# A change to a kernel

A Trainium2 kernel in Tile. Each change is traced through the code before it is run; then its result is given, and at the end why.

## The inputs

From the reference program:

~~~python
D_MODEL = 2048
BATCH = 1
SEQ = 256
DEPTH = 1
DEC_BATCH = 1
DEC_SEQ = 64
PAST_LEN = 128
CHUNK = 64
Q_BLOCK = 128
EPS = 1e-6
NEG = -1e30
N_BRANCH = 4
BRANCH_W = D_MODEL // 4
HEAD_D = 64
H_A = BRANCH_W // HEAD_D
H_B = BRANCH_W // HEAD_D
N_PREV_CHUNKS = 8
B_REACH = N_PREV_CHUNKS * CHUNK
REL_CLIP = 256
H_C = BRANCH_W // (2 * HEAD_D)
T5_BUCKETS = 32
T5_MAX_DIST = 512
H_D = BRANCH_W // HEAD_D
MLA_NOPE = 64
MLA_ROPE = 32
MLA_V = 64
Q_LORA = 3 * D_MODEL // 16
KV_LORA = D_MODEL // 16
ROPE_THETA = 10000.0
MLA_SCALE = (MLA_NOPE + MLA_ROPE) ** -0.5
IN_WIDTHS = (3 * BRANCH_W, 3 * BRANCH_W, 3 * BRANCH_W, Q_LORA + KV_LORA + MLA_ROPE,
             N_BRANCH * BRANCH_W, N_BRANCH * D_MODEL)
D_IN = sum(IN_WIDTHS)
SPLIT_POINTS = tuple(int(c) for c in np.cumsum(IN_WIDTHS)[:-1])
kernel_name = 'hybrid_streaming_encoder_step'
_first_inputs = setup_inputs
_narrow_inputs = setup_inputs
~~~

The reference program's inputs, by name, type and shape:

~~~text
x_prompt: float32 [1, 256, 2048]
x_sample: float32 [1, 64, 2048]
cache_sb_k: float32 [1, 1, 128, 8, 64]
cache_sb_v: float32 [1, 1, 128, 8, 64]
cache_band_k: float32 [1, 1, 128, 8, 64]
cache_band_v: float32 [1, 1, 128, 8, 64]
cache_diff_k: float32 [1, 1, 128, 4, 2, 64]
cache_diff_v: float32 [1, 1, 128, 4, 128]
cache_mla_ckv: float32 [1, 1, 128, 128]
cache_mla_krope: float32 [1, 1, 128, 32]
norm_pre: float32 [1, 2048]
norm_post: float32 [1, 2048]
w_in: float32 [1, 2048, 15392]
band_bias: float32 [1, 513, 8]
t5_table: float32 [32, 4]
diff_lambda: float32 [1, 4, 64]
diff_subln: float32 [1, 128]
mla_q_norm: float32 [1, 384]
mla_w_q_up: float32 [1, 384, 768]
mla_kv_norm: float32 [1, 128]
mla_w_kv_up: float32 [1, 128, 1024]
w_branch: float32 [1, 4, 512, 2048]
w_out: float32 [1, 2048, 2048]
~~~

## The kernel

This version passes the check below. Parts that the changes do not touch are left out, as marked.

~~~python
import math
from contextlib import ExitStack
import numpy as np
import concourse.bass as bass
import concourse.tile as tile
from concourse import mybir
from concourse._compat import with_exitstack
F32 = mybir.dt.float32
F32R = mybir.dt.float32r
AF = mybir.ActivationFunctionType
OP = mybir.AluOpType
AX = mybir.AxisListType
D = 2048
KC = D // 128
SP = 256
SS = 64
T = SP + SS
PAST = 128
EPS = 1e-6
NEG = -1e30
DIN = 15392
COL_A, COL_B, COL_C, COL_D, COL_G, COL_M = 0, 1536, 3072, 4608, 5152, 7200
MLA_SCALE = 96.0 ** -0.5
LAM_INIT = 0.8 - 0.6 * math.exp(-0.0)
NCP = 192
C_TRI, C_MD, C_MS, C_CS, C_OH = 0, 128, 384, 512, 832
NCE = 1216
def make_consts():
# ... lines 29 to 44 left out
    cq = np.concatenate([np.tile(cos, (8, 1)), np.tile(sin, (8, 1))], axis=1).astype(np.float32)
# ... lines 46 to 53 left out
def hybrid_streaming_kernel(ctx, tc, ins, outs):
    nc = tc.nc
    ctx.enter_context(tc.manual_schedule())
    PSUM = bass.MemoryType.PSUM
    def flat(ap, spec):
        return ap.rearrange(spec)
# ... lines 60 to 69 left out
    def rows(ap):
        names = "l b s" + "".join(" d%d" % i for i in range(len(ap.shape) - 3))
        tail = " ".join("d%d" % i for i in range(len(ap.shape) - 3))
        return ap.rearrange(f"{names} -> (l b s) ({tail})")
    O = {k: v if len(v.shape) == 2 else rows(v) for k, v in outs.items() if k not in ("xp", "xs")}
    CKT = {"A": ins["sb_k_t"], "B": ins["band_k_t"], "C": ins["diff_k_t"]}
    CV = {"A": rows(ins["cache_sb_v"]), "B": rows(ins["cache_band_v"]), "C": rows(ins["cache_diff_v"])}
    OUTK = {"A": "o_sb_k_t", "B": "o_band_k_t", "C": "o_diff_k_t"}
    OUTV = {"A": ("sb_v_p", "sb_v_s"), "B": ("band_v_p", "band_v_s"), "C": ("diff_v_p", "diff_v_s")}
    cpool = ctx.enter_context(tc.tile_pool(name="cpool", bufs=1))
    wpool = ctx.enter_context(tc.tile_pool(name="wpool", bufs=1))
    xpool = ctx.enter_context(tc.tile_pool(name="xpool", bufs=1))
    sgpool = ctx.enter_context(tc.tile_pool(name="sgpool", bufs=1))
    dpool = ctx.enter_context(tc.tile_pool(name="dpool", bufs=1, space=bass.MemoryType.DRAM))
    psm = ctx.enter_context(tc.tile_pool(name="psm", bufs=2, space=PSUM))
    psa = ctx.enter_context(tc.tile_pool(name="psa", bufs=4, space=PSUM))
    turn = [0]
    def new_pm():
        turn[0] ^= 1
        return psm.tile([128, 2, 512], F32, name="pm", tag=f"pm{turn[0]}", bufs=1)
    def spare_pm():
        return psm.tile([128, 2, 512], F32, name="sp", tag=f"pm{turn[0] ^ 1}", bufs=1)
    def att():
        return psa.tile([128, 512], F32, name="att", tag="att", bufs=4)
    ppool_ctx = ExitStack()
    ppool = ppool_ctx.enter_context(tc.tile_pool(name="ppool", bufs=1))
    xf = ppool.tile([128, KC, T + 1], F32, name="xf")
    xsq = ppool.tile([128, KC, T], F32, name="xsq")
    cp = cpool.tile([128, NCP], F32, name="cp")
    ident, sel = cp[:, 0:128], cp[:, 128:192]
    wkr = ppool.tile([128, KC, 32], F32, name="wkr")
    nrm = cpool.tile([128, 24], F32, name="nrm")
    npost = nrm[:, 0:16]
    def load_x(a, b, q=nc.sync, r=slice(0, 128)):
        q.dma_start(xf[r, a:b, :], ins["x_t"][r, a:b, :])
    eps = cpool.tile([128, 1], F32, name="eps")
    nc.gpsimd.memset(eps, EPS)
    warm = cpool.tile([128, 1], F32, name="warm")
    ones = cpool.tile([128, 128], F32, name="ones")
    nc.gpsimd.memset(ones, 1.0)
    spin = spare_pm()[:, 0]
    for _ in range(8):
        nc.tensor.matmul(spin[:, 0:128], ones, ones, start=True, stop=True)
    xhi = xpool.tile([128, KC, T], F32R, name="xhi", tag="xhi")
    xlo = xpool.tile([128, KC, T], F32R, name="xlo", tag="xlo")
    gate = xpool.tile([128, 4, 4, T], F32, name="gate", tag="gate")
    rstat = cpool.tile([128, 8], F32, name="rstat")
    rbc = cpool.tile([128, 2, T], F32, name="rbc")
    def rb(n, i=0, rows=slice(0, 128), cols=slice(0, T)):
        w = cols.stop - cols.start
        r = rbc[rows, i:i + 1, cols]
        return r[:, 0] if n == 1 else r.to_broadcast([rows.stop - rows.start, n, w])
    def scaled(out, ps, n, i=0, rows=slice(0, 128), cols=slice(0, T)):
        nc.vector.tensor_tensor(out, ps, rb(n, i, rows, cols), op=OP.mult)
    NRAW, NHL = 4, 4
    units = []
    def std_unit(src, kn, cols, mm, post=None):
        units.append(dict(src=src, kn=kn, cols=cols, mm=mm, post=post))
    def emit_load(u):
        load_part(nc.sync, u, 0, u["kn"])
    def load_part(q, u, k0, k1, c0=0, c1=None, r=slice(0, 128)):
        kn, c = u["kn"], u["cols"]
        if "raw" not in u:
            u["raw"] = wpool.tile([128, 1024], F32, name="raw", tag="raw", bufs=NRAW)
        raw = u["raw"][:, :kn * c].rearrange("p (k c) -> p k c", k=kn)
        src = u["src"].rearrange("(k p) c -> p k c", p=128)
        q.dma_start(raw[r, k0:k1, c0:c1], src[r, k0:k1, c0:c1])
    def hi_part(u, a, b):
        if "hi" not in u:
            u["hi"] = wpool.tile([128, 1024], F32R, name="whi", tag="whi", bufs=NHL)
            u["lo"] = wpool.tile([128, 1024], F32R, name="wlo", tag="wlo", bufs=NHL)
        nc.scalar.activation(u["hi"][:, a:b], u["raw"][:, a:b], AF.Copy)
    def lo_part(u, a, b):
        nc.vector.tensor_tensor(u["lo"][:, a:b], u["raw"][:, a:b], u["hi"][:, a:b].bitcast(F32), op=OP.subtract)
    def emit_split(u):
        n = u["kn"] * u["cols"]
        hi = wpool.tile([128, 1024], F32R, name="whi", tag="whi", bufs=NHL)
        raw = u["raw"][:, :n]
        lo = wpool.tile([128, 1024], F32R, name="wlo", tag="wlo", bufs=NHL)
        h, l = hi[:, :n], lo[:, :n]
        if u.get("perm"):
            raw = raw.rearrange("p (h t c) -> p t h c", t=2, c=64)
            h = h.rearrange("p (t h c) -> p t h c", t=2, c=64)
            l = l.rearrange("p (t h c) -> p t h c", t=2, c=64)
        nc.scalar.activation(h, raw, AF.Copy)
        nc.vector.tensor_tensor(l, raw, h.bitcast(F32), op=OP.subtract)
        u["hi"], u["lo"] = hi, lo
    def mm3(out, wh, wl, xh, xl, first, last):
        nc.tensor.matmul(out, wh, xh, start=first, stop=False)
        nc.tensor.matmul(out, wh, xl, start=False, stop=False)
        nc.tensor.matmul(out, wl, xh, start=False, stop=last)
    def group(wsrc, r0, c0, KN, xh, xl, post, x0=0, pers=4, cols=256):
        box = {}
        assert pers * cols == 1024
        def mk(j):
            def mm(u):
                if j == 0:
                    box["ps"] = new_pm()
                ps = box["ps"]
                h = u["hi"].rearrange("p (k c) -> p k c", c=cols)
                l = u["lo"].rearrange("p (k c) -> p k c", c=cols)
                for kk in range(pers):
                    k = j * pers + kk
                    for m in range(cols // 128):
                        mm3(ps[:, m, :T], h[:, kk, m * 128:(m + 1) * 128], l[:, kk, m * 128:(m + 1) * 128],
                            xh()[:, x0 + k, :], xl()[:, x0 + k, :], k == 0, k == KN - 1)
            return mm
        for j in range(KN // pers):
            last = j == KN // pers - 1
            std_unit(wsrc[r0 + j * pers * 128:r0 + (j + 1) * pers * 128, c0:c0 + cols], pers, cols, mk(j),
                     (lambda: post(box["ps"])) if last else None)
            units[-1]["left"] = KN // pers - 1 - j if j else 0
    XH, XL = (lambda: xhi), (lambda: xlo)
    def win(c0, post):
        group(w_in, 0, c0, KC, XH, XL, post)
    later = []
    slot = [0]
    def step(gens, active=None):
        for g in list(gens if active is None else gens[:active]):
            if g[1] > slot[0]:
                continue
            try:
                w = next(g[0])
                g[1] = slot[0] + (w or 1)
            except StopIteration:
                gens.remove(g)
    def spare_ok(most):
        return slot[0] >= len(units) or 0 < units[slot[0]].get("left", 0) <= most
    def pair(*gens):
        live = [dict(gen=g, due=0, bar=None) for g in gens]
# ... lines 200 to 221 left out
        def append(self, g):
            super().append([g, 0])
    light, heavy = Queue(), Queue()
    def defer(fn, n=2):
        later.append([slot[0] + n, fn])
    def run_background():
        for e in list(later):
            if e[0] <= slot[0]:
                later.remove(e)
                e[1]()
        step(light)
        if slot[0] >= M["last_q"]:
            step(heavy, 1)
    R = {}
    p1_ctx = ExitStack()
    def open_phase1():
        p1 = p1_ctx.enter_context(tc.tile_pool(name="p1", bufs=1))
        R["p1"] = p1
        ce = p1.tile([128, C_OH], F32, name="ce")
        nc.scalar.dma_start(ce, ins["ce"][:, 0:C_OH])
        oh = p1.tile([128, 384], F32, name="oh", tag="bp", bufs=2)
        nc.scalar.dma_start(oh, ins["ce"][:, C_OH:NCE])
        R["oh"] = oh
        R["ce"] = ce
        cq = p1.tile([128, 2, T], F32, name="cq", tag="vt", bufs=1)
        nc.scalar.dma_start(cq, ins["cq"].rearrange("p (o t) -> p o t", o=2))
        R["cq"] = cq
        R["trr"] = p1.tile([128, 256], F32R, name="trr")
        mdz = p1.tile([128, 256], F32, name="mdz")
        nc.gpsimd.memset(mdz, 0.0)
        nc.gpsimd.memset(mdz[0:64, 192:256], NEG)
        R["mdz"] = mdz
        sm = p1.tile([128, 64], F32, name="smallp")
        R["sm"] = sm
        nc.gpsimd.tensor_copy(sm[:, 0:5], nrm[:, 16:21])
        dl = ins["diff_lambda"].rearrange("l i d -> (l i d)")
        lv = p1.tile([128, 256], F32, name="lv", tag="lv")
        nc.scalar.dma_start(lv, bass.AP(tensor=dl.tensor, offset=dl.offset, ap=[[0, 128], [1, 256]]))
        R["lv"] = lv
        tab = p1.tile([128, 4], F32, name="tab")
        nc.gpsimd.memset(tab, 0.0)
        nc.scalar.dma_start(tab[0:32, :], ins["t5_table"])
        R["tab"] = tab
        scr = dpool.tile([128, 12, 384], F32, name="scr")
        R["scr"] = scr
        bb = ins["bb"]
        nc.scalar.dma_start(scr[:, 0:8, :], bass.AP(tensor=bb.tensor, offset=bb.offset,
                                                    ap=[[0, 128], [384, 8], [1, 384]]))
    def setup_small():
        yield 6
        sm, p1 = R["sm"], R["p1"]
        lv = R["lv"].rearrange("p (a b d) -> p a b d", a=2, b=2)
        pr = p1.tile([128, 2, 64], F32, name="lvp", tag="lvp")
        nc.vector.tensor_tensor(pr, lv[:, :, 0, :], lv[:, :, 1, :], op=OP.mult)
        nc.vector.tensor_reduce(sm[:, 8:10], pr, axis=AX.X, op=OP.add)
        nc.scalar.activation(sm[:, 10:12], sm[:, 8:10], AF.Exp)
        nc.vector.tensor_tensor(sm[:, 12:13], sm[:, 11:12], sm[:, 10:11], op=OP.subtract)
        nc.vector.tensor_scalar(sm[:, 13:14], sm[:, 12:13], -LAM_INIT, None, op0=OP.add)
        nc.vector.memset(sm[:, 14:15], 1.0)
        nc.vector.tensor_copy(sm[64:128, 14:15], sm[64:128, 13:14])
        nc.vector.tensor_scalar(sm[:, 15:16], sm[:, 4:5], 1.0 - LAM_INIT, None, op0=OP.mult)
        nc.scalar.activation(R["trr"][:, 0:128], R["ce"][:, C_TRI:C_TRI + 128], AF.Copy)
        nc.scalar.activation(R["trr"][:, 128:256], ones, AF.Copy)
        yield
        ps = att()
        nc.tensor.matmul(ps[0:4, :384], R["tab"], R["oh"], start=True, stop=True)
        t5 = p1.tile([4, 384], F32, name="t5", tag="t0", bufs=2)
        nc.vector.tensor_copy(t5, ps[0:4, :384])
        t5d = dpool.tile([4, 384], F32, name="t5d")
        nc.gpsimd.dma_start(t5d, t5)
        t = t5d[0]
        nc.gpsimd.dma_start(R["scr"][:, 8:12, :], bass.AP(tensor=t.tensor, offset=t.offset,
                                                          ap=[[0, 128], [384, 4], [1, 384]]))
    def toeplitz(dst, h, c0, n, r=128):
        s = R["scr"][0, h]
        nc.gpsimd.dma_start(dst, bass.AP(tensor=s.tensor, offset=s.offset + 127 + c0,
                                         ap=[[12 * 384 - 1, r], [1, n]]))
    def load_bias(heads):
        p1 = R["p1"]
        bp = p1.tile([128, 2, 256], F32, name="bp", tag="bp", bufs=2)
        bs = p1.tile([128, 192], F32, name="bs", tag="bs", bufs=2)
# ... lines 303 to 311 left out
    def copy_on(i, out, in_):
        if i % 2 == 0:
            nc.vector.tensor_copy(out, in_)
        else:
            nc.scalar.activation(out, in_, AF.Copy)
    def qblk(q, p):
        return q[:, p, 256:384]
    def softmax_front(S, SSp, bias, bsamp, scale, z, mx, st):
        for j in range(2):
            b = bias[j]
            nc.vector.tensor_tensor_reduce(z[:, j * 384:j * 384 + 128], S[j][:, 0:128], b[:, 128:256], scale, -3e38,
                                           OP.add, OP.max, mx[:, 2 * j:2 * j + 1])
            nc.vector.tensor_tensor_reduce(z[:, j * 384 + 128:j * 384 + 384], S[j][:, 128:384], b, scale, -3e38,
                                           OP.add, OP.max, mx[:, 2 * j + 1:2 * j + 2])
        SSp, zs = SSp
        nc.vector.tensor_tensor_reduce(zs, SSp, bsamp, scale, -3e38, OP.add, OP.max, mx[:, 4:5])
        nc.vector.tensor_scalar(mx[:, 5:10], mx[:, 0:5], -1.0, None, op0=OP.mult)
        for c, (a, b) in enumerate(BLK):
            nc.scalar.activation(z[:, a:b], z[:, a:b], AF.Exp, bias=mx[:, 5 + c:6 + c], accum_out=st[:, c:c + 1])
    BLK = ((0, 128), (128, 384), (384, 512), (512, 768), (768, 960))
    def pv64(z, v, vc, n, p):
        o = att()
        for blk, (a, b), first in ((0, (0, 256), True), (1, (128, 256), False), (2, (256, 320), True),
                                   (3, (256, 320), False)):
            for j in range(2):
                nc.tensor.matmul(o[64 * j:64 * j + 64, a:b], v[:, blk, vc + 64 * j:vc + 64 * j + 64], z[j][blk],
                                 start=first, stop=not first)
        put(n, p, o[:, :T])
    done = {}
    def put(n, m, o):
        if done.get(("g", n, m)):
            nc.vector.tensor_tensor(gate[:, n, m, :], o, gate[:, n, m, :], op=OP.mult)
        else:
            nc.scalar.activation(gate[:, n, m, :], o, AF.Copy)
        done[("o", n, m)] = True
    def gate_post(n, m0):
        def post(ps):
            s = R["p1"].tile([128, 2, T], F32, name="sg1", tag="vt", bufs=1)
# ... lines 350 to 367 left out
    def transposes_pt(z, p):
        p1 = R["p1"]
        zt = p1.tile([128, 1024], F32, name="zt", tag="t1", bufs=2)
# ... lines 371 to 374 left out
        else:
            tps = [att(), att()]
            ts = att()[:, 0:256].rearrange("p (a c) -> p a c", a=2)
        for j, tp in enumerate(tps):
            for b in range(3):
                nc.tensor.transpose(tp[:, b * 128:(b + 1) * 128], z[:, j * 384 + b * 128:j * 384 + (b + 1) * 128], ident)
        nc.tensor.transpose(ts[:, 0], z[:, 832:960], ident)
        nc.tensor.transpose(ts[:, 1], z[:, 768:896], ident)
        for j, tp in enumerate(tps):
            copy_on(j, zt[:, j * 384:(j + 1) * 384], tp[:, :384])
        copy_on(1, zt[:, 768:1024].rearrange("p (a c) -> p a c", a=2), ts)
        return zt
    def attn_softmax(kind, n, hf, p, q, k, v, bias_heads=None):
        p1 = R["p1"]
        if kind == "D":
            yield 2
        if bias_heads is not None:
            bp, bsamp = load_bias(bias_heads)
            bias = [bp[:, 0], bp[:, 1 if len(bias_heads) > 1 else 0]]
        else:
            bias = [R["mdz"]] * 2
            bsamp = R["mdz"][:, 0:192]
        z = p1.tile([128, 1024], F32, name="z", tag="t0", bufs=2)
        mx = p1.tile([128, 16], F32, name="mx", tag="mx", bufs=4)
        st = p1.tile([128, 16], F32, name="st", tag="st", bufs=4)
        yield 0, 1
        if p == 0:
            sp = spare_pm()
            S = [sp[:, 0], sp[:, 1]]
        else:
            S = [att(), att()]
        if kind == "D":
            for j in range(2):
                qh = q[:, 2 * p + j, :]
                nc.tensor.matmul(S[j][:, 0:128], qh[:, 0:128], k[:, j, 0:128], start=True, stop=True)
                nc.tensor.matmul(S[j][:, 128:384], qh[:, 128:256], k[:, j, 0:256], start=True, stop=True)
            scale = MLA_SCALE
        else:
            for a, n_k in ((0, 128), (128, 256)):
                for j in range(2):
                    r = slice(64 * j, 64 * j + 64)
                    nc.tensor.matmul(S[j][:, a:a + n_k], q[r, p, a:a + 128], k[r, p, 0:n_k], start=True, stop=True)
            scale = 1.0
        yield 0, 0
# ... lines 419 to 455 left out
        zt = p1.tile([128, 1024], F32, name="zt", tag="t1", bufs=2)
# ... lines 457 to 471 left out
        oc = p1.tile([128, 2, T], F32, name="oc", tag="t2", bufs=2)
# ... lines 473 to 479 left out
    def rnorm(r, sq, n):
        ps = att()
        nc.tensor.matmul(ps[:, :T], ones, sq, start=True, stop=True)
        nc.scalar.activation(r, ps[:, :T], AF.Sqrt, bias=eps, scale=1.0 / n)
        nc.vector.reciprocal(r, r)
    def rnorm_front(sq, n):
        ps = att()
        rs = R["p1"].tile([128, 8], F32, name="rs", tag="rs", bufs=4)
        for t, a in enumerate((0, 128, 192)):
            nc.tensor.matmul(ps[:, 2 * t:2 * t + 2], sq[:, a:a + 128], ones[:, 0:2], start=True, stop=True)
        nc.scalar.activation(rs[:, 0:6], ps[:, 0:6], AF.Sqrt, bias=eps, scale=1.0 / n)
        nc.vector.reciprocal(rs[:, 0:6], rs[:, 0:6])
        return rs
    def rnorm_back(rs):
        ps = att()
        for t, a in enumerate((0, 128, 192)):
            nc.tensor.transpose(ps[:, a:a + 128], rs[:, 2 * t:2 * t + 1].to_broadcast([128, 128]), ident)
        return ps[:, :T]
    def attn_stick(n, hf, p, q, k, v):
        p1 = R["p1"]
        t0 = p1.tile([128, 1024], F32, name="a0", tag="t0", bufs=2)
        t1 = p1.tile([128, 1024], F32, name="a1", tag="t1", bufs=2)
        t2 = p1.tile([128, 1024], F32, name="a2", tag="t2", bufs=2)
        yield 0, 1
        if p == 0:
            sp = spare_pm()
            S = [sp[:, 0], sp[:, 1], sp[:, :, 384:512]]
        else:
            S = [att(), att(), None]
        for kb, a, b in ((0, 0, 256), (128, 256, 384)):
            for j in range(2):
                r = slice(64 * j, 64 * j + 64)
                nc.tensor.matmul(S[j][:, a:b], k[r, p, kb:kb + 128], q[r, p, kb:256], start=True, stop=True)
        yield 0, 0
        if p:
            S[2] = att()[:, 0:256].rearrange("p (a c) -> p a c", a=2)
        nc.tensor.matmul(S[2][:, 0], k[:, p, 256:384], qblk(q, p), start=True, stop=True)
        nc.tensor.matmul(S[2][:, 1], k[:, p, 320:448], qblk(q, p), start=True, stop=True)
        def into(t):
            pr = t[:, 0:768].rearrange("p (b j c) -> p j b c", b=3, j=2)
            return [(pr[:, j], S[j][:, 0:384].rearrange("p (b c) -> p b c", b=3)) for j in range(2)] + [
                (t[:, 768:1024].rearrange("p (a c) -> p a c", a=2), S[2])]
        for (o2, s), (o1, _) in zip(into(t2), into(t1)):
            nc.scalar.activation(o2, s, AF.Relu)
            nc.scalar.activation(o1, s, AF.Relu, scale=-1.0)
        yield 1
        nc.vector.tensor_tensor(t0, t1, t2, op=OP.add)
        nc.scalar.preload_act_table_set("natural_log_exp_and_others")
        nc.scalar.activation(t0, t0, AF.Exp, scale=-1.0)
        nc.scalar.activation(t0, t0, AF.Ln, bias=1.0)
        yield 3
        nc.vector.tensor_tensor(t2, t2, t0, op=OP.add)
        nc.vector.tensor_tensor(t1, t1, t0, op=OP.add)
        def mask(t):
            md = R["ce"][:, C_MD:C_MD + 384]
            for a, b in ((0, 256), (512, 896)):
                nc.vector.tensor_tensor(t[:, a:b], t[:, a:b], md[:, 0:b - a], op=OP.mult)
        mask(t2)
        yield 1
        while M.get("split"):
            yield 1
        M["split"] = True
        parts = ((0, 512), (512, 1024))
        hl = [[sgpool.tile([128, b - a], F32R, name=nm, tag="sg", bufs=4) for a, b in parts] for nm in ("lh", "ll")]
        for h, (a, b) in zip(hl[0], parts):
            nc.scalar.activation(h, t2[:, a:b], AF.Copy)
        yield 1
        for h, l, (a, b) in zip(*hl, parts):
            nc.vector.tensor_tensor(l, t2[:, a:b], h.bitcast(F32), op=OP.subtract)
        yield 2
        L = [att(), att()]
        tri, one = R["trr"][:, 0:128], R["trr"][:, 128:256]
        for g in range(2):
            for i, h in enumerate(hl):
                nc.tensor.matmul(L[g], tri, h[g], start=i == 0, stop=False)
        for i, h in enumerate(hl):
            nc.tensor.matmul(L[0][:, 256:512], one, h[1][:, 0:256], start=False, stop=i == 1)
            nc.tensor.matmul(L[1][:, 384:512], one, h[1][:, 256:384], start=False, stop=i == 1)
        M["split"] = False
        for s, (a, b) in zip(L, parts):
            nc.vector.tensor_tensor(t1[:, a:b], t1[:, a:b], s, op=OP.add)
        nc.scalar.activation(t1, t1, AF.Exp, scale=-1.0)
        yield 3
        mask(t1)
        yield 2, 0
        both = t1[:, 0:512].rearrange("p (b j c) -> p j b c", b=2, j=2)
        pv64([(both[:, j], t1[:, 512 + 128 * j:640 + 128 * j], t1[:, 896 + 64 * j:960 + 64 * j],
               t1[:, 768 + 64 * j:832 + 64 * j]) for j in range(2)], v, p * 128, n, 2 * hf + p)
    def half_branch(kind, n, hf, col):
        H = {}
        def post_q(ps):
            p1 = R["p1"]
            q = p1.tile([128, 2, 384], F32, name="q", tag="q", bufs=3)
            scaled(q[:, :, 0:256], ps[:, :, 0:256], 2, 1, cols=slice(0, 256))
            for j in range(2):
                mine, other = slice(64 * j, 64 * j + 64), slice(64 - 64 * j, 128 - 64 * j)
                to = slice(256 + 64 * j, 320 + 64 * j)
                nc.gpsimd.memset(q[other, :, to], 0.0)
                scaled(q[mine, :, to], ps[mine, :, 256:320], 2, 1, mine, slice(256, 320))
            H["q"] = q
        def post_k(ps):
            p1 = R["p1"]
            k = p1.tile([128, 2, 448], F32, name="k", tag="k", bufs=5)
            H["k"] = k
            scaled(k[:, :, 0:320], ps[:, :, :T], 2)
            f = slice(hf * 256, hf * 256 + 256)
            nc.gpsimd.dma_start(k[:, :, 320:448], CKT[kind][f, :].rearrange("(a p) t -> p a t", p=128))
            defer(lambda: nc.sync.dma_start(O[OUTK[kind]][f, :].rearrange("(a p) t -> p a t", p=128), k[:, :, 0:320]))
        def post_v(ps):
            p1 = R["p1"]
            vt = p1.tile([128, 2, T], F32, name="vt", tag="vt", bufs=1)
            nc.scalar.activation(vt, ps[:, :, :T], AF.Copy)
            v = p1.tile([128, 4, 256], F32, name="v", tag="v", bufs=3)
            H["v"] = v
            nc.gpsimd.memset(v[64:128, 3, :], 0.0)
            nc.gpsimd.dma_start(v[:, 2, :], CV[kind][:, hf * 256:hf * 256 + 256])
            light.append(v_prep(vt))
        def v_prep(vt):
            v = H["v"]
            yield 2
            tp = att()
            for b in range(2):
                for p in range(2):
                    nc.tensor.transpose(tp[:, b * 256 + p * 128:b * 256 + p * 128 + 128], vt[:, p, b * 128:(b + 1) * 128],
                                        ident)
            ts = att()
            for p in range(2):
                nc.tensor.transpose(ts[0:64, p * 128:(p + 1) * 128], vt[:, p, 256:320], ident)
            for b in range(2):
                nc.scalar.activation(v[:, b, :], tp[:, b * 256:(b + 1) * 256], AF.Copy, scale=rstat[:, 2 * b:2 * b + 1])
            nc.scalar.activation(v[0:64, 3, :], ts[0:64, 0:256], AF.Copy, scale=rstat[0:64, 4:5])
            c0 = hf * 256
            def store():
                nc.sync.dma_start(O[OUTV[kind][0]][:, c0:c0 + 256].rearrange("(t p) c -> p t c", p=128), v[:, 0:2, :])
                r0 = 64 if kind == "B" else 0
                nc.sync.dma_start(O[OUTV[kind][1]][r0:r0 + 64, c0:c0 + 256], v[0:64, 3, :])
            defer(store)
            if kind == "A":
                gens = [attn_stick(n, hf, p, H["q"], H["k"], v) for p in range(2)]
            else:
                heads = [[4 * hf + 2 * p, 4 * hf + 2 * p + 1] if kind == "B" else [8 + 2 * hf + p] for p in range(2)]
                gens = [attn_softmax(kind, n, hf, p, H["q"], H["k"], v, heads[p]) for p in range(2)]
            heavy.append(pair(*gens))
        return [lambda: win(col + hf * 256, post_q), lambda: win(col + 512 + hf * 256, post_k),
                lambda: win(col + 1024 + hf * 256, post_v)]
    M = {}
    def post_d1(ps):
        p1 = R["p1"]
        M["qd"] = p1.tile([128, 3, T], F32, name="qd", tag="t0", bufs=2)
        M["kvd"] = p1.tile([128, 3, T], F32, name="kvd", tag="t1", bufs=2)
        scaled(M["kvd"][:, 0, :], ps[1][:, :T], 1)
        scaled(M["qd"][:, 2, :], ps[0][:, :T], 1)
        nc.scalar.activation(M["kvd"][:, 1, :], M["kvd"][:, 0, :], AF.Square)
        M["pc"] = p1.tile([128, 128], F32, name="pc", tag="pc")
        nc.gpsimd.dma_start(M["pc"], ins["ckv_t"])
        M["kr"] = sgpool.tile([96, 448], F32, name="kr", tag="sg", bufs=4)
        nc.gpsimd.dma_start(M["kr"][64:96, T:448], ins["krope_t"])
        light.append(kv_norm())
    def kv_norm():
        p1 = R["p1"]
# ... lines 640 to 645 left out
        M["ch"] = sgpool.tile([128, 448], F32R, name="ch", tag="sg", bufs=4)
        M["cl"] = sgpool.tile([128, 448], F32R, name="cl", tag="sg", bufs=4)
# ... lines 648 to 652 left out
    def post_d0(ps):
        p1 = R["p1"]
        qd = M["qd"]
        scaled(qd[:, 0:2, :], ps[:, :, :T], 2)
        sq = p1.tile([128, 3, T], F32, name="sq", tag="t2", bufs=2)
        nc.scalar.activation(sq, qd, AF.Square)
        for k in (1, 2):
            nc.gpsimd.tensor_tensor(sq[:, 0, :], sq[:, 0, :], sq[:, k, :], op=OP.add)
        M["sq"] = sq
        light.append(q_norm())
    def q_norm():
        p1 = R["p1"]
# ... lines 665 to 669 left out
        M["qh"] = p1.tile([128, 3, T], F32R, name="qh", tag="t1", bufs=2)
        M["ql"] = p1.tile([128, 3, T], F32R, name="ql", tag="t2", bufs=2)
# ... lines 672 to 676 left out
    def krope_mm():
        M["krp"] = att()
        for k in range(KC):
            c = slice(32 * (k % 4), 32 * (k % 4) + 32)
            nc.tensor.matmul(M["krp"][c, :T], wkr[:, k, :], xf[:, k, :T], start=k < 4, stop=k >= KC - 4)
    def krope():
        p1, ce, kr = R["p1"], R["ce"], M["kr"]
        ka = p1.tile([128, 2, T], F32, name="ka", tag="t0", bufs=2)
# ... lines 685 to 692 left out
        kz = p1.tile([128, 2, 448], F32, name="kz", tag="t2", bufs=2)
# ... lines 694 to 700 left out
    def kv_unit(hf):
        def mm(u):
            p1 = R["p1"]
            h, l = u["hi"], u["lo"]
            ch, cl = M["ch"], M["cl"]
            ps = new_pm()
            for i in range(2):
                a = i * 128
                mm3(ps[:, i, :448], h[:, a:a + 128], l[:, a:a + 128], ch, cl, True, True)
            v = p1.tile([128, 4, 256], F32, name="v", tag="v", bufs=3)
            M["v", hf] = v
            nc.gpsimd.memset(v[64:128, 3, :], 0.0)
            pv = [att(), att()]
            TT = ((0, 128, 0), (128, 128, 1), (320, 128, 2), (256, 64, 3))
            for t, (a, n, blk) in enumerate(TT):
                mm3(pv[t // 2][:n, (t % 2) * 256:(t % 2) * 256 + 256], ch[:, a:a + n], cl[:, a:a + n], h[:, 256:512],
                    l[:, 256:512], True, True)
            nc.scalar.activation(v[:, 0:2, :], pv[0].rearrange("p (a c) -> p a c", a=2), AF.Copy)
            for i in range(2):
                k = p1.tile([128, 2, 448], F32, name="kd", tag="k", bufs=5)
                M["k", 2 * hf + i] = k
                nc.vector.tensor_copy(k[0:64, 0, :], ps[0:64, i, :448])
                nc.scalar.activation(k[0:64, 1, :], ps[64:128, i, :448], AF.Copy)
            nc.vector.tensor_copy(v[:, 2, :], pv[1][:, 0:256])
            nc.vector.tensor_copy(v[0:64, 3, :], pv[1][0:64, 256:512])
            for i in range(2):
                nc.vector.tensor_copy(M["k", 2 * hf + i][64:128], M["kz"][64:128])
        units.append(dict(src=w_kvup[:, hf * 512:(hf + 1) * 512], kn=1, cols=512, mm=mm, post=None, perm=True))
    def q_unit(u0):
        box = {}
        def mm(u):
            h = u["hi"][:, :768].rearrange("p (k c) -> p k c", c=256)
            l = u["lo"][:, :768].rearrange("p (k c) -> p k c", c=256)
            ps = new_pm()
            box["ps"] = ps
            for j in range(2):
                for k in range(3):
                    mm3(ps[:, j, :T], h[:, k, j * 128:(j + 1) * 128], l[:, k, j * 128:(j + 1) * 128],
                        M["qh"][:, k, :], M["ql"][:, k, :], k == 0, k == 2)
        def post_rope():
            p1, ps = R["p1"], box["ps"]
            cos, sin = R["cq"][:, 0, :], R["cq"][:, 1, :]
            x1, x2 = ps[:, 0, :T], ps[:, 1, :T]
            t = p1.tile([128, 3, T], F32, name="rq", tag="t0", bufs=2)
            nc.vector.tensor_tensor(t[:, 0, :], x1, cos, op=OP.mult)
            nc.vector.tensor_tensor(t[:, 2, :], x2, sin, op=OP.mult)
            nc.vector.tensor_tensor(t[:, 0, :], t[:, 0, :], t[:, 2, :], op=OP.subtract)
            nc.vector.tensor_tensor(t[:, 1, :], x2, cos, op=OP.mult)
            nc.vector.tensor_tensor(t[:, 2, :], x1, sin, op=OP.mult)
            nc.vector.tensor_tensor(t[:, 1, :], t[:, 1, :], t[:, 2, :], op=OP.add)
            for g in range(2):
                q = p1.tile([128, 4, T], F32, name="qm", tag="q", bufs=3)
                M["q", g] = q
                for i in range(2):
                    m = 32 * (2 * g + i)
                    for o in range(2):
                        nc.gpsimd.tensor_copy(q[64 + 32 * o:96 + 32 * o, 2 * i:2 * i + 2, :],
                                              t[m:m + 32, o:o + 1, :].to_broadcast([32, 2, T]))
        def post_nope():
            ps, g = box["ps"], u0 - 1
            q = M["q", g]
            for j in range(2):
                nc.scalar.activation(q[0:64, j:4:2, :], ps[64 * j:64 * j + 64, :, :T], AF.Copy)
            heavy.append(pair(*(attn_softmax("D", 3, g, p % 2, q, M["k", p], M["v", g])
                                for p in (2 * g, 2 * g + 1))))
        units.append(dict(src=w_qup[:, u0 * 256:(u0 + 1) * 256], kn=3, cols=256, mm=mm,
                          post=post_nope if u0 else post_rope))
    def d_units():
        box = []
        def mk(j):
            def mm(u):
# ... lines 772 to 775 left out
                for kk in range(2):
# ... lines 777 to 784 left out
                    for i, m in todo:
                        w, x = wx[i]
                        nc.tensor.matmul((box[0][:, m] if m < 2 else box[1][m - 2])[:, :T], w[:, kk, m * 128:(m + 1) * 128], x[:, k, :],
                                         start=k == 0 and i == 0, stop=k == KC - 1 and i == 2)
                if j == 7:
                    krope_mm()
            return mm
        def post():
            post_d1(box[1])
            post_d0(box[0])
            light.append(krope())
        for j in range(8):
            std_unit(w_in[j * 256:(j + 1) * 256, COL_D:COL_D + 512], 2, 512, mk(j), post if j == 7 else None)
    d_units()
    def gates(n, m):
        win(COL_G + n * 512 + m * 256, gate_post(n, 2 * m))
    aq, ak, av = half_branch("A", 0, 0, COL_A)
    aq()
    ak()
    kv_unit(0)
    kv_unit(1)
    q_unit(0)
    av()
    q_unit(1)
    gates(3, 0)
    q_unit(2)
    M["last_q"] = len(units)
    for n, m in ((3, 1), (0, 0), (0, 1)):
        gates(n, m)
    for f in (half_branch("A", 0, 1, COL_A) + half_branch("B", 1, 0, COL_B) + half_branch("B", 1, 1, COL_B) +
              half_branch("C", 2, 0, COL_C)):
        f()
    gates(1, 0)
    for f in half_branch("C", 2, 1, COL_C):
        f()
    gates(1, 1)
    for m in range(2):
        gates(2, m)
    n_phase1 = len(units)
    P2 = {}
    p2_ctx = ExitStack()
    SG = {}
    def merge_post(n):
        def post(ps):
            s = sgpool.tile([128, 2, T], F32, name="sg", tag="sg", bufs=4)
            scaled(s, ps[:, :, :T], 2)
            nc.scalar.activation(s, s, AF.Sigmoid)
            SG[n] = s
        return post
    def open_phase2():
        while light or heavy or later:
            slot[0] += 1
            run_background()
        p1_ctx.close()
        pool = p2_ctx.enter_context(tc.tile_pool(name="p2", bufs=1))
        P2["ghi"] = pool.tile([128, 16, T], F32R, name="ghi")
        P2["glo"] = pool.tile([128, 16, T], F32R, name="glo")
        P2["yhi"] = pool.tile([128, 16, T], F32R, name="yhi")
        P2["ylo"] = pool.tile([128, 16, T], F32R, name="ylo")
        P2["pool"] = pool
    def split_gated(n):
        def fn():
            g = gate[:, n]
            h, l = P2["ghi"][:, 4 * n:4 * n + 4, :], P2["glo"][:, 4 * n:4 * n + 4, :]
            for m in range(4):
                nc.scalar.activation(h[:, m], g[:, m], AF.Copy)
                nc.vector.tensor_tensor(l[:, m], g[:, m], h[:, m].bitcast(F32), op=OP.subtract)
        return fn
    def branch_post(i, n, dp):
        def post(ps):
            if "scr" not in P2:
                P2["scr"] = xpool.tile([128, 4936], F32, name="scr2", tag="gate")
                P2["n"] = 0
            scr = P2["scr"]
            def part(c):
                return scr[:, 2048 + c * 640:2688 + c * 640].rearrange("p (a t) -> p a t", a=2)
# ... lines 861 to 874 left out
    GH, GL = (lambda: P2["ghi"]), (lambda: P2["glo"])
# ... lines 876 to 878 left out
        def branch(i, n):
            group(w_br, n * 512, dp * 256, 4, GH, GL, branch_post(i, n, dp), x0=4 * n)
# ... lines 881 to 892 left out
    E = {}
    def open_phase3():
        ytp = xpool.tile([128, 2, D], F32, name="ytp", tag="xhi")
        xrp = xpool.tile([128, 2, D], F32, name="xrp", tag="xlo")
# ... lines 897 to 905 left out
        npb = P2["pool"].tile([128, 256], F32, name="npb")
# ... lines 907 to 911 left out
    def out_post(e, n):
        def post(ps):
            sq = P2["scr"][:, 2048 + (e // 2 % 2) * 640:2688 + (e // 2 % 2) * 640].rearrange("p (a t) -> p a t", a=2)
            yg = sgpool.tile([128, 2, T], F32, name="yg", tag="sg", bufs=4)
            nc.scalar.activation(sq, ps[:, 0:n, :T], AF.Square)
            for i in range(n):
                nc.scalar.activation(yg[:, i, :], ps[:, i, :T], AF.Copy, scale=npost[:, e + i:e + i + 1])
            if e == 0:
                nc.vector.tensor_tensor(E["acc"], sq[:, 0, :], sq[:, 1, :], op=OP.add)
            else:
                for i in range(n):
                    nc.vector.tensor_tensor(E["acc"], E["acc"], sq[:, i, :], op=OP.add)
            if e == 12:
                nc.scalar.activation(E["fin"][:, 6:7], eps, AF.Sqrt)
                light.append(stat_acc())
            def tr():
                for t in range(2):
                    tp = att()
                    for i in range(n):
                        nc.tensor.transpose(tp[:, i * 128:(i + 1) * 128], yg[:, i, t * 128:(t + 1) * 128], ident)
                    nc.scalar.activation(E["y"][:, t, e * 128:(e + n) * 128], tp[:, 0:n * 128], AF.Copy)
                tp = att()
                for i in range(n):
                    nc.tensor.transpose(tp[0:64, i * 128:(i + 1) * 128], yg[:, i, 256:320], ident)
                r, c = (0, e) if e < 8 else (64, e - 8)
                nc.scalar.activation(E["ys"][r:r + 64, c * 128:(c + n) * 128], tp[0:64, 0:n * 128], AF.Copy)
            def gen():
                yield
                tr()
            light.append(gen())
        return post
    def stat_acc():
        yield 2
        ps = att()
        for t in range(2):
            nc.tensor.matmul(ps[:, 2 * t:2 * t + 2], E["acc"][:, t * 128:(t + 1) * 128], ones[:, 0:2],
                             start=True, stop=True)
        for h in range(2):
            nc.tensor.matmul(ps[64 * h:64 * h + 64, 4:6], E["acc"][:, 256:320], ones[:, 0:2], start=True, stop=True)
        nc.vector.tensor_scalar(E["fin"][:, 0:6], ps[:, 0:6], 1.0 / D, EPS, op0=OP.mult, op1=OP.add)
    def last_group(c0):
        us = []
        def tile_mm(t, j, ps):
            h, l = (us[j][k].rearrange("p (k c) -> p k c", c=256) for k in ("hi", "lo"))
            for kk in range(4):
                k = 4 * j + kk
                yh, yl = (P2["y" + n][:, k, 128 * t:128 * t + 128] if t < 2 else P2["g" + n][:, k, 0:128]
                          for n in ("hi", "lo"))
                nc.tensor.matmul(ps, yh, h[:, kk, :], start=k == 0, stop=False)
                nc.tensor.matmul(ps, yh, l[:, kk, :], start=False, stop=False)
                nc.tensor.matmul(ps, yl, h[:, kk, :], start=False, stop=k == KC - 1)
        def finish(t, ps):
            r, s = rstat[:, t:t + 1], rstat[:, 4 + t:5 + t]
            nc.scalar.activation(P2["scr"][:, 2048:2304], ps, AF.Square, accum_out=s)
            nc.scalar.activation(r, s, AF.Sqrt, bias=E["fin"][:, 2 * t:2 * t + 1], scale=1.0 / D)
            y, x = (E["y"][:, t], E["x"][:, t]) if t < 2 else (E["ys"], E["xs"])
            w = 0 if t < 2 else 64
            nc.vector.tensor_tensor(y[w:128, y.shape[1] - 256:], ps[w:128], E["npb"][w:128], op=OP.mult)
            nc.vector.reciprocal(r, r)
            for a in range(0, y.shape[1], 512):
                z = y[:, a:a + 512]
                nc.vector.scalar_tensor_tensor(z, z, r, x[:, a:a + 512], op0=OP.mult, op1=OP.add)
                if t < 2:
                    nc.sync.dma_start(o_xp[t * 128:(t + 1) * 128, a:a + 512], z)
                else:
                    for h, q in ((0, nc.sync), (1, nc.scalar)):
                        q.dma_start(o_xs[:, h * 1024 + a:h * 1024 + a + 512], z[64 * h:64 * h + 64])
        def new_ps():
            return new_pm()[:, 0, 0:256]
        def mk(j):
            def mm(u):
                us.append(u)
                if j == 0:
                    E["ps"] = new_ps()
                tile_mm(0, j, E["ps"])
            return mm
        def post():
            finish(0, E["ps"])
            for t in (1, 2):
                ps = new_ps()
                for j in range(4):
                    tile_mm(t, j, ps)
                finish(t, ps)
        for j in range(4):
            std_unit(w_out[j * 512:(j + 1) * 512, c0:c0 + 256], 4, 256, mk(j), post if j == 3 else None)
    YH, YL = (lambda: P2["yhi"]), (lambda: P2["ylo"])
    pre[len(units)] = [open_phase3]
    for g in range(7):
        group(w_out, 0, g * 256, KC, YH, YL, out_post(2 * g, 2))
    last_group(D - 256)
    FIRST = 8
    for q, r in ((nc.sync, slice(0, 64)), (nc.scalar, slice(64, 128))):
        load_x(0, 1, q, r)
        load_part(q, units[0], 0, 1, 0, 256, r)
    load_part(nc.sync, units[0], 0, 1, 256, 512)
    nc.scalar.activation(warm, eps, AF.Copy)
    def first_load(i):
        for k in (1,) if i == 0 else (0, 1) if i < 3 else ():
            load_x(2 * i + k, 2 * i + k + 1)
            load_part(nc.sync, units[i], k, k + 1)
        if i >= 3:
            load_x(2 * i, 2 * i + 2)
            emit_load(units[i])
    for i in range(NRAW):
        first_load(i)
    TN = ((0, 128), (1, 128), (2, 64))
    def x_hi(k):
        nc.scalar.activation(xhi[:, k, :], xf[:, k, :T], AF.Copy, scale=xf[:, k, T:T + 1])
    def x_lo(k):
        nc.vector.scalar_tensor_tensor(xlo[:, k, :], xf[:, k, :T], xf[:, k, T:T + 1], xhi[:, k, :].bitcast(F32),
                                       op0=OP.mult, op1=OP.subtract)
    def x_square(c):
        nc.scalar.activation(xsq[:, 4 * c:4 * c + 4, :], xf[:, 4 * c:4 * c + 4, :T], AF.Square)
    def x_sum(a, n, c):
        nc.vector.tensor_tensor(xsq[:, a:a + n, :], xsq[:, a:a + n, :], xsq[:, c:c + n, :], op=OP.add)
    def kr_scale():
        nc.vector.tensor_tensor(wkr, wkr, xf[:, :, T:T + 1].to_broadcast([128, KC, 32]), op=OP.mult)
    def x_rms():
        acc = xsq[:, 0, :]
        ps = M["rms"] = att()
        for t, n in TN:
            nc.tensor.matmul(ps[:n, 2 * t:2 * t + 2], acc[:, t * 128:t * 128 + n], ones[:, 0:2], start=True, stop=True)
        nc.scalar.activation(rstat[:, 0:4], ps[:, 0:4], AF.Sqrt, bias=eps, scale=1.0 / D)
        nc.scalar.activation(rstat[0:64, 4:6], ps[0:64, 4:6], AF.Sqrt, bias=eps[0:64], scale=1.0 / D)
        nc.vector.reciprocal(rstat[:, 0:4], rstat[:, 0:4])
        nc.vector.reciprocal(rstat[0:64, 4:6], rstat[0:64, 4:6])
    def x_rbc():
        tp = M["rms"][:, 64:64 + T]
        for t, n in TN:
            nc.tensor.transpose(tp[:, t * 128:t * 128 + n], rstat[:n, 2 * t:2 * t + 1].to_broadcast([n, 128]), ident[:n, :n])
        nc.scalar.activation(rbc[:, 0, :], tp, AF.Copy)
        nc.vector.tensor_scalar(rbc[:, 1, :], tp, 0.125, None, op0=OP.mult)
        ppool_ctx.close()
        open_phase1()
        light.append(setup_small())
        nc.gpsimd.dma_start(O["o_band_k_past"], rows(ins["cache_band_k"])[64:128, :])
        nc.gpsimd.dma_start(O["band_v_s"][0:64, :], CV["B"][64:128, :])
    early = {1: [lambda: x_square(0)],
             3: [lambda: x_square(1), lambda: x_sum(0, 4, 4)],
             4: [lambda: x_square(2), lambda: x_sum(0, 4, 8)],
             5: [lambda: x_square(3), lambda: x_sum(0, 4, 12)],
             6: [lambda: x_sum(0, 2, 2), lambda: x_sum(0, 1, 1), kr_scale]}
    late = {8: x_rbc}
    late_post = {7: 8}
    AHEAD = NHL - 1
    def first_split(i):
        u = units[i]
        for k in range(2):
            cuts = ((0, 256), (256, 512)) if i + k == 0 else ((0, 512),)
            x_hi(2 * i + k)
            for a, b in cuts:
                hi_part(u, 512 * k + a, 512 * k + b)
            x_lo(2 * i + k)
            for a, b in cuts:
                lo_part(u, 512 * k + a, 512 * k + b)
    for i in range(AHEAD):
        first_split(i)
        first_load(NRAW + i)
    for i, u in enumerate(units):
        slot[0] = i
        if FIRST <= i + NRAW - 1 < len(units):
            emit_load(units[i + NRAW - 1])
        for fn in pre.get(i, ()):
            fn()
        for fn in early.get(i, ()):
            fn()
        if i + AHEAD < FIRST:
# ... lines 1079 to 1090 left out
        for j, at in late_post.items():
# ... lines 1092 to 1096 left out
_INS = ["x_prompt", "x_sample", "cache_sb_v", "cache_band_k", "cache_band_v", "cache_diff_v",
        "w_in", "t5_table",
        "diff_lambda", "norm_post", "mla_w_kv_up", "w_branch", "w_out"]
_OUTS = [("xp", (1, SP, D)), ("xs", (1, SS, D)),
# ... lines 1101 to 1104 left out
def kernel(**inputs):
# ... lines 1106 to 1111 left out
    x_t = np.concatenate([np.concatenate([x_p, x_s]), np.asarray(inputs["norm_pre"])]).T
# ... lines 1113 to 1125 left out
    feed, ins, outs = {}, {}, {}
    for n, a in arrays.items():
        feed[f"in_{n}"] = a
        ins[n] = nc.dram_tensor(f"in_{n}", a.shape, mybir.dt.from_np(a.dtype), kind="ExternalInput").ap()
    for n, s in _OUTS:
        outs[n] = nc.dram_tensor(f"out_{n}", s, F32, kind="ExternalOutput").ap()
# ... lines 1132 to 1135 left out
    def token_major(a, shape):
        a = np.ascontiguousarray(a.T)
        return a[:SP].reshape(1, 1, SP, *shape), a[SP:].reshape(1, 1, SS, *shape)
# ... lines 1139 to 1147 left out
~~~

## The check

Each version is built for the chip and then run in the instruction-level simulator with its race detector on. The run must end, and the outputs must be finite and agree with the reference within bounds. A version can fail by a data race, a semaphore race, a deadlock, NaN or inf, wrong values, a read of memory that it has not written, or a refusal by the build. The simulator fills memory that was never written with NaN and refuses most reads of bytes that still belong to an earlier tile. Tile gives a tile its slot at its first write; tiles of one tag take their slots in the order in which the code first writes them, while other ready work may be reordered; a deadlock over slots is found when the kernel is built.

## Change 1, to the kernel above

~~~diff
--- before.py
+++ after.py
@@ -100,8 +100,8 @@
     wkr = ppool.tile([128, KC, 32], F32, name="wkr")
     nrm = cpool.tile([128, 24], F32, name="nrm")
     npost = nrm[:, 0:16]
-    def load_x(a, b, q=nc.sync, r=slice(0, 128)):
-        q.dma_start(xf[r, a:b, :], ins["x_t"][r, a:b, :])
+    def load_x(a, b):
+        nc.sync.dma_start(xf[:, a:b, :], ins["x_t"][:, a:b, :])
     eps = cpool.tile([128, 1], F32, name="eps")
     nc.gpsimd.memset(eps, EPS)
     warm = cpool.tile([128, 1], F32, name="warm")
@@ -127,13 +127,13 @@
         units.append(dict(src=src, kn=kn, cols=cols, mm=mm, post=post))
     def emit_load(u):
         load_part(nc.sync, u, 0, u["kn"])
-    def load_part(q, u, k0, k1, c0=0, c1=None, r=slice(0, 128)):
+    def load_part(q, u, k0, k1, c0=0, c1=None):
         kn, c = u["kn"], u["cols"]
         if "raw" not in u:
             u["raw"] = wpool.tile([128, 1024], F32, name="raw", tag="raw", bufs=NRAW)
         raw = u["raw"][:, :kn * c].rearrange("p (k c) -> p k c", k=kn)
         src = u["src"].rearrange("(k p) c -> p k c", p=128)
-        q.dma_start(raw[r, k0:k1, c0:c1], src[r, k0:k1, c0:c1])
+        q.dma_start(raw[:, k0:k1, c0:c1], src[:, k0:k1, c0:c1])
     def hi_part(u, a, b):
         if "hi" not in u:
             u["hi"] = wpool.tile([128, 1024], F32R, name="whi", tag="whi", bufs=NHL)
@@ -397,7 +397,7 @@
         z = p1.tile([128, 1024], F32, name="z", tag="t0", bufs=2)
         mx = p1.tile([128, 16], F32, name="mx", tag="mx", bufs=4)
         st = p1.tile([128, 16], F32, name="st", tag="st", bufs=4)
-        yield 0, 1
+        yield 0, 1 if kind == "C" else 2
         if p == 0:
             sp = spare_pm()
             S = [sp[:, 0], sp[:, 1]]
@@ -500,7 +500,7 @@
         t0 = p1.tile([128, 1024], F32, name="a0", tag="t0", bufs=2)
         t1 = p1.tile([128, 1024], F32, name="a1", tag="t1", bufs=2)
         t2 = p1.tile([128, 1024], F32, name="a2", tag="t2", bufs=2)
-        yield 0, 1
+        yield 0, 2
         if p == 0:
             sp = spare_pm()
             S = [sp[:, 0], sp[:, 1], sp[:, :, 384:512]]
@@ -536,28 +536,22 @@
                 nc.vector.tensor_tensor(t[:, a:b], t[:, a:b], md[:, 0:b - a], op=OP.mult)
         mask(t2)
         yield 1
-        while M.get("split"):
-            yield 1
-        M["split"] = True
-        parts = ((0, 512), (512, 1024))
-        hl = [[sgpool.tile([128, b - a], F32R, name=nm, tag="sg", bufs=4) for a, b in parts] for nm in ("lh", "ll")]
-        for h, (a, b) in zip(hl[0], parts):
-            nc.scalar.activation(h, t2[:, a:b], AF.Copy)
+        hl = [t.bitcast(F32R) for t in (t0, t2)]
+        nc.scalar.activation(hl[0], t2, AF.Copy)
         yield 1
-        for h, l, (a, b) in zip(*hl, parts):
-            nc.vector.tensor_tensor(l, t2[:, a:b], h.bitcast(F32), op=OP.subtract)
-        yield 2
+        nc.vector.tensor_tensor(hl[1], t2, t0, op=OP.subtract)
+        yield 2, 0
         L = [att(), att()]
         tri, one = R["trr"][:, 0:128], R["trr"][:, 128:256]
         for g in range(2):
             for i, h in enumerate(hl):
-                nc.tensor.matmul(L[g], tri, h[g], start=i == 0, stop=False)
+                nc.tensor.matmul(L[g], tri, h[:, 512 * g:512 * g + 512], start=i == 0, stop=False)
         for i, h in enumerate(hl):
-            nc.tensor.matmul(L[0][:, 256:512], one, h[1][:, 0:256], start=False, stop=i == 1)
-            nc.tensor.matmul(L[1][:, 384:512], one, h[1][:, 256:384], start=False, stop=i == 1)
-        M["split"] = False
-        for s, (a, b) in zip(L, parts):
-            nc.vector.tensor_tensor(t1[:, a:b], t1[:, a:b], s, op=OP.add)
+            nc.tensor.matmul(L[0][:, 256:512], one, h[:, 512:768], start=False, stop=i == 1)
+            nc.tensor.matmul(L[1][:, 384:512], one, h[:, 768:896], start=False, stop=i == 1)
+        for g, s in enumerate(L):
+            a = t1[:, 512 * g:512 * g + 512]
+            nc.vector.tensor_tensor(a, a, s, op=OP.add)
         nc.scalar.activation(t1, t1, AF.Exp, scale=-1.0)
         yield 3
         mask(t1)
@@ -802,14 +796,15 @@
     aq()
     ak()
     kv_unit(0)
+    av()
     kv_unit(1)
+    gates(3, 0)
     q_unit(0)
-    av()
+    gates(3, 1)
     q_unit(1)
-    gates(3, 0)
     q_unit(2)
     M["last_q"] = len(units)
-    for n, m in ((3, 1), (0, 0), (0, 1)):
+    for n, m in ((0, 0), (0, 1)):
         gates(n, m)
     for f in (half_branch("A", 0, 1, COL_A) + half_branch("B", 1, 0, COL_B) + half_branch("B", 1, 1, COL_B) +
               half_branch("C", 2, 0, COL_C)):
@@ -1000,10 +995,9 @@
         group(w_out, 0, g * 256, KC, YH, YL, out_post(2 * g, 2))
     last_group(D - 256)
     FIRST = 8
-    for q, r in ((nc.sync, slice(0, 64)), (nc.scalar, slice(64, 128))):
-        load_x(0, 1, q, r)
-        load_part(q, units[0], 0, 1, 0, 256, r)
-    load_part(nc.sync, units[0], 0, 1, 256, 512)
+    load_part(nc.scalar, units[0], 0, 1, 0, 256)
+    load_x(0, 1)
+    load_part(nc.scalar, units[0], 0, 1, 256, 512)
     nc.scalar.activation(warm, eps, AF.Copy)
     def first_load(i):
         for k in (1,) if i == 0 else (0, 1) if i < 3 else ():
@@ -1022,10 +1016,13 @@
                                        op0=OP.mult, op1=OP.subtract)
     def x_square(c):
         nc.scalar.activation(xsq[:, 4 * c:4 * c + 4, :], xf[:, 4 * c:4 * c + 4, :T], AF.Square)
-    def x_sum(a, n, c):
-        nc.vector.tensor_tensor(xsq[:, a:a + n, :], xsq[:, a:a + n, :], xsq[:, c:c + n, :], op=OP.add)
+    def x_square_pool(c):
+        x = xf[:, 4 * c:4 * c + 4, :T]
+        nc.gpsimd.tensor_tensor(xsq[:, 4 * c:4 * c + 4, :], x, x, op=OP.mult)
+    def x_sum(a, n, c, on=nc.vector):
+        on.tensor_tensor(xsq[:, a:a + n, :], xsq[:, a:a + n, :], xsq[:, c:c + n, :], op=OP.add)
     def kr_scale():
-        nc.vector.tensor_tensor(wkr, wkr, xf[:, :, T:T + 1].to_broadcast([128, KC, 32]), op=OP.mult)
+        nc.gpsimd.tensor_tensor(wkr, wkr, xf[:, :, T:T + 1].to_broadcast([128, KC, 32]), op=OP.mult)
     def x_rms():
         acc = xsq[:, 0, :]
         ps = M["rms"] = att()
@@ -1046,11 +1043,12 @@
         light.append(setup_small())
         nc.gpsimd.dma_start(O["o_band_k_past"], rows(ins["cache_band_k"])[64:128, :])
         nc.gpsimd.dma_start(O["band_v_s"][0:64, :], CV["B"][64:128, :])
-    early = {1: [lambda: x_square(0)],
-             3: [lambda: x_square(1), lambda: x_sum(0, 4, 4)],
-             4: [lambda: x_square(2), lambda: x_sum(0, 4, 8)],
-             5: [lambda: x_square(3), lambda: x_sum(0, 4, 12)],
-             6: [lambda: x_sum(0, 2, 2), lambda: x_sum(0, 1, 1), kr_scale]}
+    early = {0: [lambda: x_square_pool(0)],
+             1: [lambda: x_square(1)] + [lambda n=n: x_sum(0, n, n, nc.gpsimd) for n in (4, 2, 1)],
+             3: [lambda: x_square(2)],
+             5: [lambda: x_square(3), lambda: x_sum(8, 4, 12)],
+             6: [lambda: x_sum(8, 2, 10), lambda: x_sum(8, 1, 9), lambda: x_sum(0, 1, 8)]}
+    early[4] = [kr_scale]
     late = {8: x_rbc}
     late_post = {7: 8}
     AHEAD = NHL - 1
~~~

### Trace

1. The hunks in order.
 - `load_x` and `load_part` lose their queue/row or row arguments; buffers `xf` and `raw`, now all 128 partitions per DMA.
 - `attn_softmax` and `attn_stick`: the second yield becomes `0, 1 if kind == "C" else 2` and `0, 2`; pacing of tiles in tags t0, mx, st, t1, t2 and of PSUM `pm`/`att`.
 - `attn_stick` split: the four `sg` tiles and the `M["split"]` guard go; `t0` and `t2`, bitcast to F32R, hold high and low parts; `L` matmuls index 512-column halves.
 - Unit order: `av()` moves before `kv_unit(1)`, `gates(3, 0)` before `q_unit(0)`, `gates(3, 1)` before `q_unit(1)`; touches tags vt, v, k, q, pm0/pm1, raw, whi, wlo.
 - First loads: `units[0]` pieces on the ACT queue, `load_x(0, 1)` on SP.
 - `x_square_pool` and an `on` argument; `kr_scale` to GpSimd; buffers `xsq`, `wkr`.
 - `early` table: new slots for squares, sums and `kr_scale`.

2. First loads. Does every byte still get written? `load_part(nc.scalar, units[0], 0, 1, 0, 256)` and `(…, 256, 512)` cover k=0, `load_x(0, 1)` covers `xf[:, 0]`, and `first_load(0)` runs k=1 only. The two halves of k=0 are disjoint, and `raw` is created once by `"raw" not in u`. All printed calls match the new signatures: `load_x(2 * i + k, 2 * i + k + 1)` and `load_part(nc.sync, u, 0, u["kn"])`. Covered.

3. The square sums. Do the trees add each of 16 chunks exactly once? Slot 0 squares 0..3 on GpSimd, slot 1 squares 4..7 on ACT, then `x_sum(0, 4, 4)`, `(0, 2, 2)`, `(0, 1, 1)` leave chunks 0..7 in chunk 0. Slots 3 and 5 square 8..11 and 12..15; `x_sum(8, 4, 12)`, `(8, 2, 10)`, `(8, 1, 9)`, then `(0, 1, 8)`. Total 16. `x_rms` reads `xsq[:, 0, :]`, the final sum. All operands are SBUF, so GpSimd may touch them, and Tile orders the three engines by tracked dependencies. The Trainium skill (GPSIMD Engine Reference) warns that consecutive Pool instructions do not order different cores, but each sum stays in its own partitions.

4. `kr_scale` at slot 4 reads `xf[:, :, T:T + 1]` for all 16 chunks. Loads before the loop reach unit 6 (`first_load(NRAW + i)`, i = 0..2); unit 7's load is inside left-out lines. `x_square(3)` at slot 5 reads chunks 14 and 15, so unit 7's load precedes slot 5 in the old code; whether it precedes slot 4 is unprinted. `first_split` for unit 7 falls where `i + AHEAD < FIRST`, i = 4, which limits it to at most that slot. The verdict does not rest here.

5. The stick split. Does anything still need `t0` or the plain `t2`? `t2 += t0` and `t1 += t0` come earlier, then `mask(t2)`. The Copy into `hl[0]` overwrites `t0` with the F32R-rounded `t2`; the subtract reads `t2` and `t0` and writes `t2` element for element in place, giving the remainder. Matmuls read only `hl`. Later steps use `t1` alone. Old halves `h[1][:, 0:256]` and `h[1][:, 256:384]` become columns 512:768 and 768:896, the same data. Values stand, and F32R bytes are produced by F32R writes.

6. Unit order, counted slots. Tag v (3 slots): `kv_unit(0)`, then av's `v`, then `kv_unit(1)`: three tiles. Tag k (5): one plus four. Tag q (3): one plus two `qm`. These counts fit as before.

7. Tag vt, one slot. Who owns it? `cq = p1.tile([128, 2, T], F32, name="cq", tag="vt", bufs=1)` is first written by the DMA in `open_phase1`, called from `x_rbc`. The last printed reader of `cq` is `post_rope`, the post of `q_unit(0)`: `cos, sin = R["cq"][:, 0, :], R["cq"][:, 1, :]`. Other takers of the slot are `post_v` (`vt = p1.tile([128, 2, T], F32, name="vt", tag="vt", bufs=1)`) and `gate_post` (`sg1`, `tag="vt", bufs=1`). In the old order `q_unit(0)` came before `av()` and every gate, so `cq` was finished when `vt` took the slot. In the new order `av()` and `gates(3, 0)` precede `q_unit(0)`.

8. Does that block? `post_v` issues `nc.scalar.activation(vt, ps[:, :, :T], AF.Copy)`. Its first write needs the slot, which frees only after every access of `cq`, including those in `post_rope`. So `vt`'s write waits for `q_unit(0)`'s five or six VectorE ops.

9. Can `q_unit(0)` run ahead, if ready work is reordered? Follow PSUM: `new_pm` alternates two one-slot tags. aq, ak, kv0, av, kv1, gates(3,0), q0 take X, Y, X, Y, X, Y, X. So gates(3,0) shares tag Y with av. Av's bank is released only after the blocked copy into `vt` reads it, so the first matmul of gates(3,0) waits too.

10. Weights: gates(3,0) is KN 16 with `pers=4`, so four units, each with one `whi` and one `wlo` tile of `NHL` = 4 slots. Their splits fill all four slots and free only after their matmuls, which wait on tag Y. `q_unit(0)`'s `whi` is the fifth and is first written after those four, since tiles of one tag are first written in code order. Its split therefore waits on gates(3,0)'s matmuls.

11. The ring closes: `vt` copy waits for `post_rope`; `post_rope` waits for `q_unit(0)`'s matmuls; these wait for a `whi` slot; that waits for gates(3,0)'s matmuls; those wait for tag Y; tag Y waits for the `vt` copy. With ACT kept in program order the ring is shorter still, since `q_unit(0)`'s Copy split sits on the same engine after the blocked copy. No schedule escapes.

12. Remaining: yield pacing. `yield 0, 1 if kind == "C" else 2` is a two-element tuple; its use by `pair` is left out, so it adds nothing certain. Dropping `M["split"]` removes only the guard for `sg` slots that the generator no longer takes.

13. Weighing: arithmetic, coverage and engine legality hold on the printed lines; the unseen load of unit 7 is only a possibility. The slot cycle on tag vt is certain and is met when the kernel is built, before any simulation. The forecast is a deadlock over slots: `cq` still awaits its reader in `q_unit(0)` while `vt` and `sg1` ask for its single slot.

Verdict before the run: it deadlocks (chance of passing: 3 in 100).

### Result

The version deadlocked.

~~~text
DeadlockException: Deadlock detected!
Tile vt_998 (needed by I-999, InstActivation from kernel.py::585) is waiting for a slot of tag 'vt' (without tag= or offset=, a tile's tag is its name) of pool 'p1' (bufs=1); all of that tag's slots are held by cq_490.
Tile raw_1145 (needed by I-1146, InstDMACopy from kernel.py::136) is waiting for a slot of tag 'raw' (without tag= or offset=, a tile's tag is its name) of pool 'wpool' (bufs=4); all of that tag's slots are held by raw_1003, raw_1043, raw_1074, raw_1115.
Tile pm_1049 (needed by I-1050, InstMatmult from kernel.py::158) is waiting for a slot of tag 'pm1' of pool 'psm' (bufs=1); all of that tag's slots are held by pm_883.
If the tiles on a line above must be live at the same time, raise bufs= for their tag or give some of them another tag.
  line 1130, in kernel: with tile.TileContext(nc) as tc:
~~~

## Trying a fix

Steps 7 and 8 found this fault, and step 11 closes its ring: `vt_998` waits for `cq_490` on the one `vt` slot, the first matmul into `pm_1049` waits for `pm_883`, and `raw_1145` waits behind four held `raw` slots. `cq` needs a different slot.

~~~diff
--- before.py
+++ after.py
@@ -244,5 +244,5 @@
         R["oh"] = oh
         R["ce"] = ce
-        cq = p1.tile([128, 2, T], F32, name="cq", tag="vt", bufs=1)
+        cq = sgpool.tile([128, 2, T], F32, name="cq", tag="sg", bufs=4)
         nc.scalar.dma_start(cq, ins["cq"].rearrange("p (o t) -> p o t", o=2))
         R["cq"] = cq
~~~

`attn_stick` no longer takes `sg` slots, so `cq` with `kr`, `ch` and `cl` fills exactly four. At 2560 bytes `cq` equals the largest `sg` tile and adds no space; a new slot in `p1` would likely overflow. `vt` then holds only short-lived tiles, and the new unit order stays. The risks are a left-out `sg` user, the earlier `kr_scale`, and tag `q` pressure under the new pacing. Chance of passing: 77 in 100.

The patched version was refused by the build.

~~~text
DOES NOT COMPILE: [INTERNAL_ERROR] [NCC_INLA001] Unhandled exception with message: === BIR verification failed ===
Reason: Instruction output is consumed by FP32r matmult I-1741 but is not rounded to FP32r
Instruction: I-1501
Opcode: TensorTensor
Instruction Source: (TensorTensor: I-1501)Source Kernel "kernel:"File "kernel.py",line 526
Output index: 0
Argument AP:
Access Pattern: [[1024,128],[1,1024]]
Offset: 0
Memory Location: {a0_1406}@SB<0,152160>(128x4096)#Internal DebugInfo: <a0_1406||[128, 1024]>
[cut]
~~~

### A second try, on top of the first

The first fault is gone and another that it hid shows. The build names I-1501, the line 526 TensorTensor, most likely `t0 = t1 + t2`: it writes all 1024 columns of `a0_1406` as plain F32, and FP32r matmul I-1741 reads that location through `t.bitcast(F32R)`. The later Copy into `hl[0]` rounds the bytes, yet the verifier also counts the earlier writer, so step 5's closing claim was insufficient. `t2` has the same slip: `Relu`, add and `mask` write it before `hl[1]` does. Change 1 brought in both bitcasts. Both parts need tiles written only as F32R. The high part can follow the dead `a0` in tag `t0`; the low part still reads `t2`, so two 512-column `sg` tiles take it. The rest of the message is cut.

~~~diff
--- before.py
+++ after.py
@@ -537,8 +537,12 @@
         mask(t2)
         yield 1
-        hl = [t.bitcast(F32R) for t in (t0, t2)]
-        nc.scalar.activation(hl[0], t2, AF.Copy)
+        hi = p1.tile([128, 1024], F32R, name="lh", tag="t0", bufs=2)
+        nc.scalar.activation(hi, t2, AF.Copy)
         yield 1
-        nc.vector.tensor_tensor(hl[1], t2, t0, op=OP.subtract)
+        lo = [sgpool.tile([128, 512], F32R, name="ll", tag="sg", bufs=4) for _ in range(2)]
+        for g in range(2):
+            c = slice(512 * g, 512 * g + 512)
+            nc.vector.tensor_tensor(lo[g], t2[:, c], hi[:, c].bitcast(F32), op=OP.subtract)
+        hl = [[hi[:, 0:512], hi[:, 512:1024]], lo]
         yield 2, 0
         L = [att(), att()]
@@ -546,8 +550,8 @@
         for g in range(2):
             for i, h in enumerate(hl):
-                nc.tensor.matmul(L[g], tri, h[:, 512 * g:512 * g + 512], start=i == 0, stop=False)
+                nc.tensor.matmul(L[g], tri, h[g], start=i == 0, stop=False)
         for i, h in enumerate(hl):
-            nc.tensor.matmul(L[0][:, 256:512], one, h[:, 512:768], start=False, stop=i == 1)
-            nc.tensor.matmul(L[1][:, 384:512], one, h[:, 768:896], start=False, stop=i == 1)
+            nc.tensor.matmul(L[0][:, 256:512], one, h[1][:, 0:256], start=False, stop=i == 1)
+            nc.tensor.matmul(L[1][:, 384:512], one, h[1][:, 256:384], start=False, stop=i == 1)
         for g, s in enumerate(L):
             a = t1[:, 512 * g:512 * g + 512]
~~~

Every F32R operand in the stick branch now lies in a tile that only F32R writes fill. Both generators of a pair need at most four `sg` slots, and `cq`, `kr`, `ch` and `cl` have their last printed uses before `last_q`. `lh` waits only for a dead `a0`, and no tag grows. The remaining risks are the left-out lines and the simulator's verdict on the new pacing and on `kr_scale`. Chance of passing: 80 in 100.

The patched version passed the check.

The run confirms that the two patches together pass. The `sg` move for `cq` alone ended the deadlock, since the build then went on to the refusal. The patched version was not run on a chip. The second patch meets a rule of the build: it puts the same high and low values into other tiles, and the matmuls of the refused version would also have read bytes last written as F32R. They give up the in-place split, so `attn_stick` takes `sg` slots again. Placing `q_unit(0)` before `av()` was another place to mend, which was not tried. The likely overflow of `p1` guessed at left-out lines.

## Why change 1 failed

The deciding rule is that a slot frees only after the accesses of its tile. It is inferred from the deadlock message, where the old tile still holds the slot; the check's text does not spell it out. What protected the lines before the change was the unit order: `q_unit(0)` preceded `av()` and every gate.

The second rule is the build's, as the message puts it: an instruction output that an FP32r matmult consumes must be rounded to FP32r, and here the verifier also counts the earlier writer of the tile. The refusal named an earlier F32 writer of the same tile, although the Copy into `hl[0]` wrote it again as F32R. Before the change, the `sg` tiles were declared F32R, so no F32 instruction wrote them.

On a chip. The build stops while the instructions are being ordered, so no program exists and nothing reaches a chip.

The trace in hindsight. The forecast of a deadlock over slots was right. Steps 7 and 8 decided it.

Step 1 calls the changed yield the second one; in `attn_stick` it is the first. Nothing turned on that.

Step 8, "five or six VectorE ops": `post_rope` has six on VectorE, and four of them read `cq`.

Step 10, "splits fill all four slots": the message lists no `whi` or `wlo` wait, but four held `raw` tiles. That points to splits not yet run. The ring through ACT order that step 11 adds as "shorter still" is the likelier one.

Step 4 rested on left-out lines; the patched version keeps `early[4] = [kr_scale]` and passes, which settles that doubt. Step 5 looked at the last writes of `t0` and `t2` and passed over the F32 writes before them; the build refused the first try on such a write of `t0`. Step 13's "engine legality" held, but operand rounding was a further rule of the build.

To carry over. When units are reordered, list each tag whose slots differently named tiles share, and check, where its slots are full, that the last reader of the tile that must free one can still run without waiting, through any chain, for the next tile's first write. When a tile is bitcast to F32R for a matmul, check each of its writers, not the last one alone.
